# A change to a kernel

A Trainium2 kernel in raw Bass. Each change is traced through the code before it is run; then its result is given, and at the end why.

## The inputs

From the reference program:

~~~python
D_MODEL = 1024
BATCH = 1
SEQ = 256
DEPTH = 2
HEAD_DIM = 128
A_GROUPS = 4
A_GROUP_DIM = 128
A_WIDTH = A_GROUPS * A_GROUP_DIM
CHUNK = 128
NSA_HEADS = 8
NSA_KV_GROUPS = 2
NSA_WIDTH = NSA_HEADS * HEAD_DIM
NSA_KV_WIDTH = 3 * 2 * NSA_KV_GROUPS * HEAD_DIM
CMP_BLOCK = 32
CMP_STRIDE = 16
SLC_BLOCK = 64
N_SELECT = 16
WINDOW = 512
Q_BLOCK = 32
MEM_TOKENS = 256
MEM_HEADS = 4
MEM_WIDTH = MEM_HEADS * HEAD_DIM
ROPE_DIM = HEAD_DIM // 4
ROPE_THETA = 500000.0
EPS = 1e-6
NEG_INF = -1e30
FORCED_SCORE = 1e4
IN_SIZES = (A_WIDTH, A_WIDTH, A_WIDTH,
            NSA_WIDTH, NSA_WIDTH, NSA_HEADS * 3, NSA_KV_WIDTH,
            MEM_WIDTH, MEM_WIDTH,
            3 * D_MODEL)
D_IN = sum(IN_SIZES)
kernel_name = "hybrid_gmlp_nsa_memory_block"
_drawn_inputs = setup_inputs
def setup_inputs(seed: int = 0) -> dict:
    key = jax.random.key(seed)
    ks = jax.random.split(key, 24)
    f32 = jnp.float32
    def nrm(k, shape, scale):
        return jax.random.normal(k, shape, f32) * scale
    x = nrm(ks[0], (BATCH, SEQ, D_MODEL), 1.0)
    mem = nrm(ks[1], (BATCH, MEM_TOKENS, D_MODEL), 1.0)
    offsets = jax.random.randint(ks[2], (BATCH, 1), 0, 4096, dtype=jnp.int32)
    positions = offsets + jnp.arange(SEQ, dtype=jnp.int32)[None, :]
    return {
        "x": x,
        "mem": mem,
        "positions": positions,
        "norm_gain": 1.0 + nrm(ks[3], (DEPTH, D_MODEL), 0.05),
        "w_in": nrm(ks[4], (DEPTH, D_MODEL, D_IN), D_MODEL ** -0.5),
        "ln_v_gain": 1.0 + nrm(ks[5], (DEPTH, A_WIDTH), 0.05),
        "ln_v_bias": nrm(ks[6], (DEPTH, A_WIDTH), 0.02),
        "w_spatial": nrm(ks[7], (DEPTH, A_GROUPS, CHUNK, CHUNK), 0.5 * CHUNK ** -0.5),
        "b_spatial": 1.0 + nrm(ks[8], (DEPTH, A_GROUPS, CHUNK), 0.1),
        "cmp_pe_k": nrm(ks[9], (DEPTH, CMP_BLOCK, HEAD_DIM), 0.1),
        "cmp_w1_k": nrm(ks[10], (DEPTH, CMP_BLOCK, HEAD_DIM, HEAD_DIM), (CMP_BLOCK * HEAD_DIM) ** -0.5),
        "cmp_w2_k": nrm(ks[11], (DEPTH, HEAD_DIM, HEAD_DIM), HEAD_DIM ** -0.5),
        "cmp_pe_v": nrm(ks[12], (DEPTH, CMP_BLOCK, HEAD_DIM), 0.1),
        "cmp_w1_v": nrm(ks[13], (DEPTH, CMP_BLOCK, HEAD_DIM, HEAD_DIM), (CMP_BLOCK * HEAD_DIM) ** -0.5),
        "cmp_w2_v": nrm(ks[14], (DEPTH, HEAD_DIM, HEAD_DIM), HEAD_DIM ** -0.5),
        "mem_norm_gain": 1.0 + nrm(ks[15], (D_MODEL,), 0.05),
        "w_mem_kv": nrm(ks[16], (DEPTH, D_MODEL, 2 * MEM_WIDTH), D_MODEL ** -0.5),
        "w_branch_a": nrm(ks[17], (DEPTH, A_WIDTH, D_MODEL), A_WIDTH ** -0.5),
        "w_branch_b": nrm(ks[18], (DEPTH, NSA_WIDTH, D_MODEL), NSA_WIDTH ** -0.5),
        "w_branch_c": nrm(ks[19], (DEPTH, MEM_WIDTH, D_MODEL), MEM_WIDTH ** -0.5),
        "w_out": nrm(ks[20], (DEPTH, D_MODEL, D_MODEL), D_MODEL ** -0.5),
        "final_norm_gain": 1.0 + nrm(ks[21], (D_MODEL,), 0.05),
    }
def setup_inputs(seed=0):
    import zlib
    import numpy as np
    out = dict(_drawn_inputs(seed))
    spreads = {}
    factors = {'ln_v_gain': 7.064,
     'ln_v_bias': 28.478,
     'cmp_pe_k': 56.375,
     'cmp_pe_v': 4.681,
     'mem_norm_gain': 8.0,
     'cmp_w1_k': 2.865,
     'cmp_w2_k': 2.817}
    for name, (base, spread) in spreads.items():
        noise = np.random.default_rng([zlib.crc32(name.encode()), seed]).standard_normal(out[name].shape)
        drawn = base * np.exp(spread * noise) if base else spread * noise
        out[name] = __import__('jax').numpy.asarray(drawn.astype(out[name].dtype))
    for name, factor in factors.items():
        out[name] = (out[name] * factor).astype(out[name].dtype)
    return out
~~~

## The kernel

This version passes the check below. Parts that the changes do not touch are left out, as marked.

~~~python
from contextlib import ExitStack
import numpy as np
import concourse.bass as bass
from concourse import mybir
F32 = mybir.dt.float32
F32R = mybir.dt.float32r
I32 = mybir.dt.int32
ACT = mybir.ActivationFunctionType
ALU = mybir.AluOpType
AX = mybir.AxisListType
P = 128
D = 1024
S = 256
M = 256
DEPTH = 2
KT = D // P
HD = 128
# ... lines 18 to 21 left out
AW = 512
AG = 4
CB, CS = 32, 16
NCMP = 16
HALF = 16
ROT = 32
EPS = 1e-6
NEG = -1e30
SCALE = float(HD) ** -0.5
THETA = 500000.0
TWO_PI_HI = 6.28125
TWO_PI_MID = 0.0019350051879882812
TWO_PI_LO = 3.0199159819585e-07
INV_TWO_PI = 0.15915494309189535
ROUND = 12582912.0
PI_IN = 3.1415925
# ... lines 38 to 41 left out
BLOCKS = (["MK0", "MK1", "MV0", "MV1", "KC", "VC", "KS", "KW", "VS", "VW", "AV0", "AV1", "AU0", "AU1", "AZ0", "AZ1",
           "WK0", "WK1", "WV0", "WV1", "Q0", "Q1", "Q2", "Q3", "CQ0", "CQ1", "CZ0", "CZ1", "BZ0", "BZ1", "BZ2", "BZ3"]
          + [f"MG{i}" for i in range(12)] + [f"BR{i}" for i in range(8)] + [f"OUT{i}" for i in range(4)])
AT = {name: i for i, name in enumerate(BLOCKS)}
NB = len(BLOCKS)
NC = 2 * NB
KIND = ["".join(c for c in name if c.isalpha()) for name in BLOCKS]
TOKEN_MAJOR = ("MV", "VS", "VW", "AV", "OUT")
COPIED = ("MK", "MV", "KC", "VC", "KS", "KW", "VS", "VW", "AV", "AU", "Q", "CQ")
ROPED = ("KC", "KS", "KW", "Q")
# ... lines 52 to 55 left out
NU = len(UNITS)
FIRST_SLOT = AT["CZ0"]
PV_OF = {}
for _u, (_k, _h) in enumerate(UNITS):
    if _k == "mem" or (_k == "late" and _h % REP == REP - 1) or (_k == "early" and _h % REP == 2):
# ... lines 61 to 68 stand in the diff
BLK_HI = {AT["VS"]: 0, AT["AU0"]: 1}
CMP_DIAG = {AT["WV0"]: 0, AT["Q0"]: 1}
CMP_TANH = {AT["WV0"]: 0, AT["Q0"]: 1}
CMP_OUT = {AT["WV1"]: 0, AT["Q1"]: 1}
OA_HI = {AT["WV0"]: 0, AT["WV1"]: 1}
# ... lines 74 to 76 left out
for _n, _w in (("gain", KT), ("pe_k", CB), ("pe_v", CB), ("wg", KT * 24), ("w2_k", HD), ("w2_v", HD), ("ws", AG * P)):
# ... lines 78 to 80 left out
def trunk(nc, x, mem, positions, stream, par, rows, mem_gain, final_gain, rot_consts, out):
    ctx = ExitStack()
    with ctx:
        def sb(name, shape, dt=F32):
            return ctx.enter_context(nc.sbuf_tensor(name, shape, dt))
        def sem(name):
            return ctx.enter_context(nc.semaphore(name))
        def bank(name, width=512):
# ... lines 89 to 94 left out
        xs = sb("xs", [P, 2, D])
# ... lines 96 to 100 left out
        xn = gates[:, 0:8, :].rearrange("p a b -> p (a b)").rearrange("p (t d) -> p t d", t=2)
        mems = gates[:, 8:16, :].rearrange("p a b -> p (a b)").rearrange("p (t d) -> p t d", t=2)
# ... lines 103 to 125 left out
        rot = mix[0:ROT, 0:2, :].rearrange("p a n -> p (a n)")
        cosb = sb("cosb", [ROT, S])
        sinb = sb("sinb", [ROT, S])
        pos = zt[0:ROT, 0:S].bitcast(I32)
        rc = sb("rc", [ROT, 2])
        pars = sb("pars", [P, NPAR])
        lnb = sb("lnb", [P, 3, AW])
# ... lines 133 to 142 left out
        diag = sb("diag", [P, HD])
        hs = sb("hs", [P, 32])
        hst = sb("hst", [P, 32])
        sq = sb("sq", [P, 2, 4])
        ss = sb("ss", [P, 2])
        rstd = sb("rstd", [P, 2])
        minus_half = sb("minus_half", [P, 2])
# ... lines 150 to 153 left out
        sc = bank("sc", 1024)
# ... lines 155 to 159 left out
        raw_in = [sem(f"raw_in{i}") for i in range(RAW)]
        mem_in = [sem("mem_in0"), sem("mem_in1")]
        x_in, consts_in, pars_in, memory_in = map(sem, ("x_in", "consts_in", "pars_in", "memory_in"))
        memory_out, out_done = sem("memory_out"), sem("out_done")
        hi_done, lo_done, chunk_used = sem("hi_done"), sem("lo_done"), sem("chunk_used")
        consts = sem("consts")
        wsm = sem("wsm")
        angle, trig, tables, const_step, mean_sq = map(sem, ("angle", "trig", "tables", "const_step", "mean_sq"))
        summed, squares, rstd_ready, xn_ready = sem("summed"), sem("squares"), sem("rstd_ready"), sem("xn_ready")
        h_tr, h_hi_done, h_lo_done = sem("h_tr"), sem("h_hi_done"), sem("h_lo_done")
        copied, shuffled, roped, rope_step = sem("copied"), sem("shuffled"), sem("roped"), sem("rope_step")
        tanh_z, gated = sem("tanh_z"), sem("gated")
        tanh_m = sem("tanh_m")
        wg_split_hi, wg_split_lo = sem("wg_split_hi"), sem("wg_split_lo")
        g_mm, g_tanh, g_half, g_tr, g_ready = map(sem, ("g_mm", "g_tanh", "g_half", "g_tr", "g_ready"))
        v_stats, lstd_step, vn_scaled, vn_gained, vn_ready = map(
            sem, ("v_stats", "lstd_step", "vn_scaled", "vn_gained", "vn_ready"))
        ua_ready, mixed_a, oa_sum, oa_prod, oa_hi, oa_lo = map(
            sem, ("ua_ready", "mixed_a", "oa_sum", "oa_prod", "oa_hi", "oa_lo"))
        blk_ready, blk_hi, blk_lo = sem("blk_ready"), sem("blk_hi"), sem("blk_lo")
        diag_ready, cmp_sum, cmp_tanh, cmp_act, cmp_mm, cmp_ready = map(
            sem, ("diag_ready", "cmp_sum", "cmp_tanh", "cmp_act", "cmp_mm", "cmp_ready"))
        scores, maxed, expd, wstep, weighted = sem("scores"), sem("maxed"), sem("expd"), sem("wstep"), sem("weighted")
# ... lines 183 to 194 stand in the diff
            return l * N_ROPE + count_before(ROPED, AT[name]) + 1
        def n_gated(l, name):
            return l * N_GATED + count_before(GATED, AT[name]) + 1
        def wait_evacuated(eng, l, b):
# ... lines 199 to 206 left out
            if k in COPIED:
                eng.wait_ge(copied, n_copied(l, name))
            elif k in GATED:
                eng.wait_ge(gated, n_gated(l, name))
            elif k == "MG":
                eng.wait_ge(tanh_m, 12 * l + p - AT["MG0"] + 1)
            elif k == "BR":
                eng.wait_ge(mix_prod, 8 * l + p - AT["BR0"] + 1)
            else:
                eng.wait_ge(x_added, 4 * l + p - AT["OUT0"] + 1)
# ... lines 217 to 231 left out
        def copy_target(b):
            k, name = KIND[b], BLOCKS[b]
            i = int(name[len(k):] or 0)
            return {"MK": lambda: mk[:, 2 * i:2 * i + 2, :], "MV": lambda: mv[:, :, 256 * i:256 * i + 256],
                    "KC": lambda: kc, "VC": lambda: vc, "KS": lambda: key_view(P, 0), "KW": lambda: key_view(P, 1),
# ... lines 237 to 244 left out
        def rope_view(b):
            k = KIND[b]
            if k in ("KS", "KW"):
                t = key_view(ROT, 0 if k == "KS" else 1)
                r = rot.rearrange("p (g t n) -> p g t n", g=2, t=2)
                tab = [y[:, :].rearrange("p (t n) -> p t n", t=2).unsqueeze(1).to_broadcast([ROT, 2, 2, P])
                       for y in (cosb, sinb)]
                return t, r, *tab
# ... lines 253 to 258 stand in the diff
            def chunk(c):
                if c >= RAW:
                    sp.wait_ge(lo_done, c - RAW + 1)
                sp.dma_start(raw[:, c % RAW, :], stream[c]).then_inc(raw_in[c % RAW], 16)
            sp.dma_start(mems[:, 0, :], mem[0:P, :]).then_inc(mem_in[0], 16)
            for l in range(DEPTH):
                if l:
                    wait_block(sp, l - 1, AT["BR7"])
                    if l == 1:
                        sp.wait_ge(memory_out, 32)
                    sp.dma_start(o_hi[:, 0:KT, :].rearrange("p k m -> p (k m)").bitcast(F32), memory_hi).then_inc(memory_in, 16)
                    sp.dma_start(o_lo[:, 0:KT, :].rearrange("p k m -> p (k m)").bitcast(F32), memory_lo).then_inc(memory_in, 16)
                for i in range(NC):
                    if l == 0 and i == 4:
                        sp.dma_start(xs[:, :, :], x.rearrange("(t p) d -> p t d", p=P)).then_inc(x_in, 16)
                    if i == 4:
                        after(sp, cmp_ready, 2 * l)
                        after(sp, oa_sum, 2 * l)
                        after(sp, h_lo_done, KT * (l + 1) if l else 0)
                        sp.dma_start(pars[:, :], par[l]).then_inc(pars_in, 16)
                        sp.dma_start(lnb[:, :, :], rows[l:l + 1].to_broadcast([P, 3, AW])).then_inc(pars_in, 16)
                    chunk(l * NC + i)
                    if l == 0 and i == 6:
                        sp.wait_ge(h_lo_done, KT)
                        sp.wait_ge(h_hi_done, KT)
                        sp.dma_start(memory_hi, o_hi[:, 0:KT, :].rearrange("p k m -> p (k m)").bitcast(F32)).then_inc(memory_out, 16)
                        sp.dma_start(memory_lo, o_lo[:, 0:KT, :].rearrange("p k m -> p (k m)").bitcast(F32)).then_inc(memory_out, 16)
            sp.wait_ge(oa_sum, 2 * DEPTH)
# ... lines 287 to 293 stand in the diff
        @block.tensor
        def _(pe):
            def three(dst, a_hi, a_lo, b_hi, b_lo, first, last):
                pe.matmul(dst, a_hi, b_hi, start=first, stop=False, skip_group_check=True)
                pe.matmul(dst, a_lo, b_hi, start=False, stop=False, skip_group_check=True)
                return pe.matmul(dst, a_hi, b_lo, start=False, stop=last, skip_group_check=True)
            def transposes_in(n, src):
                if n == 0:
                    pe.wait_ge(consts, 2)
                banks = [sc[:, 0:512], sc[:, 512:1024], tr, tc]
# ... lines 304 to 311 left out
            def work(l, step, part):
                c = l * NC + 2 * step + part
                b, half = halves(step)[part]
# ... lines 315 to 321 left out
                if k in ("WK", "WV"):
# ... lines 323 to 326 left out
                    pair = 2 * (b - AT[k + "0"]) + half
# ... lines 328 to 360 left out
                mm.then_inc(chunk_used, 1)
# ... lines 362 to 380 left out
            def compress_sum(l, i):
                pe.wait_ge(diag_ready, 2 * l + i + 1)
# ... lines 383 to 386 left out
                pe.matmul(tr[:, 0:32], diag[:, :], fold[:, :], start=True, stop=True).then_inc(cmp_sum, 1)
# ... lines 388 to 397 left out
            def score(l, u):
                kind, h = UNITS[u]
                if u == 0:
                    pe.wait_ge(diag_ready, 2 * l + 2)
# ... lines 402 to 415 left out
                if kind == "late":
# ... lines 417 to 420 left out
                    pe.matmul(sc[:, 528:784], identr[:, :], neg[:, 0, NCMP:], start=False, stop=True).then_inc(scores, 1)
# ... lines 422 to 471 left out
            for l in range(DEPTH):
                if l == 0:
                    transposes_in(0, mems)
                else:
                    pe.wait_ge(memory_in, 32 * l)
                for b in range(NB):
                    if b == AT["MV1"]:
                        transposes_in(1 + l, xn)
                    if b == AT["WK0"]:
                        pe.wait_ge(blk_lo, 2 * l + 1)
                    if b == AT["WV0"]:
                        pe.wait_ge(blk_lo, 2 * l + 2)
# ... lines 484 to 489 stand in the diff
                            pe.wait_ge(mix_prod, 8 * l + b - AT["BR0"] - 1)
                        else:
                            pe.wait_ge(expd, NU * (l + 1))
                    if b == AT["OUT0"]:
                        pe.wait_ge(mix_lo, 8 * l + 4)
                    if b == AT["OUT1"]:
# ... lines 496 to 504 left out
                        compress_sum(l, 1)
                    if b == AT["Q1"]:
                        compress_out(l, 1)
                    if 0 <= s < NU:
# ... lines 509 to 517 stand in the diff
                    if b == AT["AU0"]:
                        turn_gates(l)
                    if 1 <= s <= NU:
                        turn(l, s - 1)
        @block.scalar
        def _(act):
            def split(c):
                if c >= DEPTH * NC:
                    return
                act.wait_ge(raw_in[c % RAW], 16 * (c // RAW + 1))
                if c >= SPL:
                    act.wait_ge(chunk_used, c - SPL + 1)
                act.activation(w_hi[:, c % SPL, :], raw[:, c % RAW, :], ACT.Copy).then_inc(hi_done, 1)
            def square(n, src):
                if n == 1:
                    act.wait_ge(x_in, 16)
                    act.wait_ge(xn_ready, 2)
                for t in range(2):
                    if n == 0:
                        act.wait_ge(mem_in[t], 16)
                    act.activation(xn[:, t, :], src[:, t, :], ACT.Square,
                                   accum_out=sq[:, t, 0:1]).then_inc(squares, 1)
            def square_part(l, i):
# ... lines 541 to 547 stand in the diff
                banks = [sc[:, 0:512], sc[:, 512:1024], tr, tc]
                if n >= 2:
                    wait_block(act, n - 2, AT["OUT3"])
                for k in range(KT):
                    act.wait_ge(h_tr, 4 * n + k // 2 + 1)
                    act.activation(hi[:, k, :], banks[k // 2][:, 256 * (k % 2):256 * (k % 2) + 256], ACT.Copy,
                                   scale=gain[:, k:k + 1]).then_inc(h_hi_done, 1)
            def first_half(l, b):
                k = KIND[b]
                if k in COPIED:
                    wait_block(act, l, b)
                    if k == "MK" or k == "MV":
                        after(act, pv_done, NPV * l)
                    scale = SCALE if k in ("Q", "CQ") else 1.0
                    act.activation(copy_target(b), bank_view(b), ACT.Copy, scale=scale)\
                       .then_inc(copied, 1)
                elif k in GATED:
                    wait_block(act, l, b)
                    after(act, gated, l * N_GATED + count_before(GATED, b))
                    act.activation(zt[:, :], pj[b % 2][:, :], ACT.Tanh, scale=0.5).then_inc(tanh_z, 1)
# ... lines 568 to 573 left out
            def exps(l, u):
# ... lines 575 to 577 left out
                if kind == "mem":
                    pm = probs_mem()
                    for t in range(2):
                        ins = act.activation(pm[:, t, :], sc[:, 256 * t:256 * t + 256], ACT.Exp,
                                             bias=negmax[:, 0, t:t + 1], accum_out=sums[:, 0, t:t + 1])
                elif kind == "late":
                    act.activation(probs[:, 0, 0:NCMP], sc[:, 0:NCMP], ACT.Exp, bias=negmax[:, 0, 0:1],
                                   accum_out=sums[:, 0, 0:1])
                    for br in range(2):
                        a = NCMP + P * br
                        ins = act.activation(probs[:, :, a:a + P], sc2[:, :, a:a + P], ACT.Exp,
                                             bias=negmax[:, 0, br + 1:br + 2], accum_out=sums[:, 0, br + 1:br + 2])
                else:
                    for j in range(2):
                        for i, (a, e) in enumerate(((0, NCMP), (NCMP, NCMP + P), (NCMP + P, NCMP + 2 * P))):
                            ins = act.activation(probs[:, j, a:e], sc[:, 512 * j + a:512 * j + e], ACT.Exp,
                                                 bias=negmax[:, j, i:i + 1], accum_out=sums[:, j, i:i + 1])
                ins.then_inc(expd, 1)
            def copy_turned(l, u):
# ... lines 597 to 600 left out
                if kind == "mem":
                    act.activation(pt[:, 0:2, 0:256], tr[:, :].rearrange("p (k n) -> p k n", k=2),
                                   ACT.Copy).then_inc(pt_ready, 1)
# ... lines 604 to 612 left out
                act.activation(dst, trv, ACT.Copy)
                act.activation(ptc[:, P * hh:P * (hh + n)], tc[0:NCMP, P * hh:P * (hh + n)],
                               ACT.Copy).then_inc(pt_ready, 1)
            def out_hi(l, u):
                i = PV_OF[u]
                act.wait_ge(o_prod, l * NPV + i + 1)
                act.activation(out_place(o_hi, u), out_source(u), ACT.Copy).then_inc(ob_hi, 1)
            def mix_high(l, i):
                act.wait_ge(mix_add, 2 * (8 * l + i + 1))
                act.activation(h_hi[:, i, :], mix[:, 0, :], ACT.Copy).then_inc(mix_hi, 1)
            act.dma_start(mems[:, 1, :], mem[P:2 * P, :]).then_inc(mem_in[1], 16)
            act.dma_start(mgain[:, :], mem_gain).then_inc(consts_in, 16)
            act.wait_ge(const_step, 5)
            act.activation(sums[:, 0, 0:2], minus_half[:, :], ACT.Square)
            act.dma_start(rc[:, :], rot_consts).then_inc(consts_in, 16)
            act.dma_start(pos, positions.to_broadcast([ROT, S])).then_inc(consts_in, 16)
            act.wait_ge(consts, 1)
            square(0, mems)
            split(0)
            split(1)
            act.wait_ge(consts_in, 48)
# ... lines 634 to 647 stand in the diff
                    if b > 0:
                        first_half(l, b - 1)
                    if b == AT["MV1"]:
                        norm_hi(1 + l, h_hi, pars[:, PAR["gain"]])
                    if b == AT["MV0"]:
                        act.wait_ge(pars_in, 32 * (l + 1))
                        after(act, g_mm, l)
                        act.activation(wg_hi[:, :], pars[:, PAR["wg"]], ACT.Copy).then_inc(wg_split_hi, 1)
                    if b == AT["AV1"]:
                        act.wait_ge(g_mm, l + 1)
                        act.activation(gt, tr[0:24, 0:S], ACT.Tanh, scale=0.5).then_inc(g_tanh, 1)
                    if b == AT["AU1"]:
                        act.wait_ge(g_tr, l + 1)
                        act.activation(bgate[:, :, :], tc[:, 0:48].rearrange("p (t n) -> p t n", t=2),
                                       ACT.Copy).then_inc(g_ready, 1)
                    if b in BLK_HI:
                        i = BLK_HI[b]
                        act.wait_ge(blk_ready, 6 * l + 3 * i + 3)
                        if l == 0 and i == 0:
# ... lines 667 to 679 stand in the diff
                        act.wait_ge(cmp_sum, 2 * l + i + 1)
                        act.activation(hst[:, :], tr[:, 0:32], ACT.Tanh, scale=0.5).then_inc(cmp_tanh, 1)
                    if b in CMP_OUT:
                        i = CMP_OUT[b]
                        act.wait_ge(cmp_mm, 2 * l + i + 1)
                        if i == 0:
                            act.activation(keys[:, :, 0:NCMP], tc[:, 0:32].rearrange("p (g n) -> p g n", g=2),
                                           ACT.Copy, scale=0.5).then_inc(cmp_ready, 1)
                        else:
                            act.activation(vcmp[:, :], tc[0:NCMP, 0:256], ACT.Copy, scale=0.5).then_inc(cmp_ready, 1)
                    if b in OA_HI:
                        t = OA_HI[b]
                        act.wait_ge(oa_prod, 2 * l + t + 1)
                        act.activation(o_hi[:, 0:4, P * t:P * t + P], oa_view(t), ACT.Copy).then_inc(oa_hi, 1)
                    if 0 <= s < NU:
                        exps(l, s)
                    if s - 2 in PV_OF:
# ... lines 697 to 708 stand in the diff
            def split(c):
                if c >= DEPTH * NC:
                    return
                dve.wait_ge(hi_done, c + 1)
                if c >= SPL:
                    dve.wait_ge(chunk_used, c - SPL + 1)
                dve.tensor_tensor(w_lo[:, c % SPL, :], raw[:, c % RAW, :], w_hi[:, c % SPL, :].bitcast(F32),
                                  ALU.subtract).then_inc(lo_done, 1)
            def normalise(n, src, dst):
                for t in range(2):
                    dve.wait_ge(rstd_ready, 2 * n + t + 1)
# ... lines 720 to 729 stand in the diff
                    dve.wait_ge(h_hi_done, KT * n + k - k % 2 + 2)
                    dve.scalar_tensor_tensor(lo[:, k, :], banks[k // 2][:, 256 * (k % 2):256 * (k % 2) + 256],
                                             gain[:, k:k + 1], hi[:, k, :].bitcast(F32), ALU.mult,
                                             ALU.subtract).then_inc(h_lo_done, 1)
            def shuffle(l, b):
# ... lines 735 to 740 stand in the diff
                k = KIND[b]
                i = b - AT[k + "0"]
                dve.wait_ge(tanh_z, l * N_GATED + count_before(GATED, b) + 1)
                if k == "AZ":
                    dst = ot[:, :]
                    after(dve, ob_lo, NPV * l)
                    after(dve, ob_hi, NPV * l)
                    after(dve, ua_ready, 2 * l + i)
                else:
                    dst = {"CZ": zc, "BZ": zb}[k][:, 2 * i:2 * i + 2, :].rearrange("p a n -> p (a n)")
                dve.scalar_tensor_tensor(dst, zt[:, :], 1.0, pj[b % 2][:, :], ALU.add, ALU.mult).then_inc(gated, 1)
                if k == "AZ":
# ... lines 753 to 755 left out
                    dve.scalar_tensor_tensor(u2, ot[:, :], 0.25, u2, ALU.mult, ALU.mult).then_inc(ua_ready, 1)
# ... lines 757 to 763 left out
            def layernorm_scale(l):
                dve.wait_ge(v_stats, 4 * l + 4)
                dve.wait_ge(lstd_step, 2 * l + 2)
                for t in range(2):
                    dve.tensor_scalar(vn[:, t, :], vn[:, t, :], mvar[:, t, 0:1], lstd[:, t:t + 1], ALU.subtract,
                                      ALU.mult).then_inc(vn_scaled, 1)
            def mix_products(l, i):
                b = AT["BR0"] + i
                wait_block(dve, l, b)
                dve.wait_ge(tanh_m, 12 * (l + 1))
                after(dve, mix_lo, 8 * l + i)
                after(dve, mix_hi, 8 * l + i)
                for br in range(2):
                    dve.scalar_tensor_tensor(mix[:, br, :], gates[:, KT * br + i, :], 1.0,
                                             pj[b % 2][:, 256 * br:256 * br + 256], ALU.add, ALU.mult)
                a = 512 * (b % 2)
                dve.scalar_tensor_tensor(mix[:, 2, :], gates[:, 2 * KT + i, :], 1.0, sc[:, a:a + 256],
                                         ALU.add, ALU.mult).then_inc(mix_prod, 1)
            def add_out(l, i):
                b = AT["OUT0"] + i
                wait_block(dve, l, b)
                xv = xs[:, :, 256 * i:256 * i + 256]
                dve.tensor_tensor(xv, pj[b % 2][:, :].rearrange("p (t n) -> p t n", t=2), xv, ALU.add)\
                   .then_inc(x_added, 1)
            def maxima(l, u):
# ... lines 789 to 795 left out
                elif kind == "late":
                    dve.tensor_reduce(negmax[:, 0, 0:1], sc[:, 0:NCMP], AX.X, ALU.max, negate=True).then_inc(maxed, 1)
                    dve.tensor_reduce(negmax[:, 0, 1:3],
                                      sc2[:, :, NCMP:NCMP + 2 * P].rearrange("p j (b n) -> p b j n", b=2),
                                      AX.XY, ALU.max, negate=True).then_inc(maxed, 1)
                else:
                    dve.tensor_reduce(negmax[:, :, 0:1], sc2[:, :, 0:NCMP], AX.X, ALU.max,
                                      negate=True).then_inc(maxed, 1)
                    dve.tensor_reduce(negmax[:, :, 1:3],
                                      sc2[:, :, NCMP:NCMP + 2 * P].rearrange("p j (b n) -> p j b n", b=2),
                                      AX.X, ALU.max, negate=True).then_inc(maxed, 1)
            def weigh(l, u):
# ... lines 808 to 810 left out
                if kind == "mem":
# ... lines 812 to 814 left out
                    for t in range(2):
                        ins = dve.tensor_scalar(pm[:, t, :], pm[:, t, :], weight[:, 0, t:t + 1], None, ALU.mult)
                    ins.then_inc(weighted, 1)
# ... lines 818 to 823 left out
                dve.tensor_tensor(weight[:, 0:m, :], weight[:, 0:m, :],
                                  bgate[:, tile, 3 * h:3 * h + 3 * m].rearrange("p (m n) -> p m n", m=m),
                                  ALU.mult).then_inc(wstep, 1)
                dve.wait_ge(wstep, n + 2)
                for j in range(m):
                    dve.scalar_tensor_tensor(probs[:, j, 0:NCMP], probs[:, j, 0:NCMP], weight[:, j, 0:1],
                                             keep[:, tile, :], ALU.mult, ALU.mult)
                    for br in range(2):
                        a = NCMP + P * br
                        v = probs[:, :, a:a + P] if late else probs[:, j, a:a + P]
                        ins = dve.tensor_scalar(v, v, weight[:, j, br + 1:br + 2], None, ALU.mult)
                ins.then_inc(weighted, 1)
            def out_product(l, u):
                kind, h = UNITS[u]
                i = PV_OF[u]
                dve.wait_ge(pv_done, l * NPV + i + 1)
                after(dve, ob_lo, l * NPV + i)
                after(dve, ob_hi, l * NPV + i)
                if kind == "mem":
                    dve.wait_ge(gated, n_gated(l, "CZ1"))
                    dve.scalar_tensor_tensor(ot[:, 0:256], pv[:, 0:256], 0.25, zc[:, h, :], ALU.mult, ALU.mult)\
                       .then_inc(o_prod, 1)
                    return
                dve.wait_ge(gated, n_gated(l, "BZ3"))
                g = h // REP
                t = 1 if kind == "late" else 0
                dve.scalar_tensor_tensor(ot[:, :].rearrange("p (h n) -> p h n", h=REP),
# ... lines 851 to 856 stand in the diff
            split(1)
# ... lines 858 to 885 stand in the diff
                    s = b - FIRST_SLOT
                    if b == AT["OUT0"]:
                        mix_products(l, 7)
# ... lines 889 to 905 stand in the diff
                        shuffle(l, b - 1)
                    if b > 0 and KIND[b - 1] in GATED:
# ... lines 908 to 915 stand in the diff
                                          ALU.subtract).then_inc(wg_split_lo, 1)
                    if b == AT["AV1"]:
                        dve.wait_ge(g_tanh, l + 1)
                        dve.tensor_scalar(gt, gt, 0.5, 0.5, ALU.mult, ALU.add).then_inc(g_half, 1)
# ... lines 920 to 923 left out
                    if b in (AT["WK1"], AT["WV0"]):
# ... lines 925 to 927 left out
                        after(dve, oa_prod, 2 * l + t)
                        dve.tensor_tensor(ot[:, :], (mi, pv)[t][:, :], lnb[:, 2, :], ALU.add).then_inc(oa_sum, 1)
                    if b in CMP_TANH:
                        i = CMP_TANH[b]
                        dve.wait_ge(cmp_tanh, 2 * l + i + 1)
                        after(dve, cmp_mm, 2 * l + i)
# ... lines 934 to 958 stand in the diff
                pool.wait_ge(shuffled, i + 1)
                pool.tensor_tensor(r, r, si, ALU.mult).then_inc(rope_step, 1)
                pool.tensor_tensor(t, t, co, ALU.mult).then_inc(rope_step, 1)
                pool.wait_ge(rope_step, 2 * i + 2)
                pool.tensor_tensor(t, t, r, ALU.add).then_inc(roped, 1)
            def make_blocks(l, i):
                if i == 0:
                    pool.wait_ge(roped, n_roped(l, "KC"))
# ... lines 967 to 972 left out
                for part in range(2):
                    for g in range(GROUPS):
                        ins = pool.tensor_tensor(blk[:, CS * part:CS * part + CS, g, 0:NCMP - 1],
                                                 src[:, :, g, part:part + NCMP - 1],
                                                 pe_[:, CS * part:CS * part + CS].unsqueeze(2)
                                                 .to_broadcast([P, CS, NCMP - 1]), ALU.add)
                    ins.then_inc(blk_ready, 1)
                pool.memset(blk[:, :, :, NCMP - 1:NCMP], 0.0).then_inc(blk_ready, 1)
            def split_blocks(l, i):
                pool.wait_ge(blk_hi, 2 * l + i + 1)
                pool.tensor_tensor(o_lo[:, 4 * i:4 * i + 4, :].rearrange("p a b -> p (a b)"),
                                   blk.rearrange("p l g n -> p (l g n)"),
                                   o_hi[:, 4 * i:4 * i + 4, :].rearrange("p a b -> p (a b)").bitcast(F32),
                                   ALU.subtract).then_inc(blk_lo, 1)
# ... lines 987 to 990 left out
            pool.memset(minus_half[:, :], -0.5).then_inc(const_step, 1)
            pool.memset(sq[:, :, :], 0.0).then_inc(consts, 1)
# ... lines 993 to 1019 left out
            for l in range(DEPTH):
                for b in range(NB):
                    s = b - FIRST_SLOT
                    if b == AT["MK0"]:
                        inverse_root(1 + l)
                        pool.wait_ge(pars_in, 32 * (l + 1))
# ... lines 1026 to 1028 left out
                    if b > 0 and KIND[b - 1] in ROPED:
                        if l == 0 and KIND[b - 1] == "KC":
                            pool.wait_ge(tables, 2)
# ... lines 1032 to 1038 left out
                    if b == AT["AU0"]:
# ... lines 1040 to 1045 left out
                        pool.tensor_tensor(lstd[:, :], lstd[:, :], minus_half[:, :], ALU.pow).then_inc(lstd_step, 1)
# ... lines 1047 to 1055 left out
                    if b in (AT["WK1"], AT["WV0"]):
                        t = 0 if b == AT["WK1"] else 1
                        pool.wait_ge(oa_sum, 2 * l + t + 1)
                        pool.tensor_tensor(oa_view(t), ot[:, :].rearrange("p (g n) -> p g n", g=AG), oa_view(t),
                                           ALU.mult).then_inc(oa_prod, 1)
                    if b in OA_HI:
# ... lines 1062 to 1064 left out
                        pool.tensor_tensor(o_lo[:, 0:4, P * t:P * t + P], oa_view(t),
                                           o_hi[:, 0:4, P * t:P * t + P].bitcast(F32), ALU.subtract).then_inc(oa_lo, 1)
                    if s - 2 in PV_OF:
                        u = s - 2
                        pool.wait_ge(ob_hi, l * NPV + PV_OF[u] + 1)
                        pool.tensor_tensor(out_place(o_lo, u), out_source(u), out_place(o_hi, u).bitcast(F32),
                                           ALU.subtract).then_inc(ob_lo, 1)
                    if 1 <= b - AT["BR0"] <= 8:
                        i = b - AT["BR0"] - 1
                        n = 8 * l + i
                        pool.wait_ge(mix_prod, n + 1)
                        pool.tensor_tensor(mix[:, 0, :], mix[:, 0, :], mix[:, 1, :], ALU.add).then_inc(mix_add, 1)
                        pool.wait_ge(mix_add, 2 * n + 1)
                        pool.tensor_tensor(mix[:, 0, :], mix[:, 0, :], mix[:, 2, :], ALU.add).then_inc(mix_add, 1)
# ... lines 1079 to 1084 stand in the diff
    branch = np.concatenate([a["w_branch_a"], a["w_branch_b"], a["w_branch_c"]], axis=1)
    kv0 = 3 * AW + 2 * D + 24
    cq0 = kv0 + 6 * GROUPS * HD
    start = {"AU": 0, "AV": AW, "AZ": 2 * AW, "Q": 3 * AW, "BZ": 3 * AW + D, "CQ": cq0, "CZ": cq0 + AW,
             "MG": cq0 + 2 * AW}
    for i, k in enumerate(("KC", "VC", "KS", "VS", "KW", "VW")):
        start[k] = kv0 + i * GROUPS * HD
    stream = np.empty((DEPTH, NC, P, CW), np.float32)
    for l in range(DEPTH):
        for step in range(NB):
            for part, (b, half) in enumerate(halves(step)):
# ... lines 1096 to 1100 left out
                elif k == "BR":
                    w = branch[l, D * half:D * half + D, P * i:P * i + P]
# ... lines 1103 to 1146 left out
~~~

## The check

Each version is built for the chip and then run in the instruction-level simulator with its race detector on. The run must end, and the outputs must be finite and agree with the reference within bounds. A version can fail by a data race, a semaphore race, a deadlock, NaN or inf, wrong values, a read of memory that it has not written, or a refusal by the build. The simulator fills memory that was never written with NaN and refuses most reads of bytes that still belong to an earlier tile.

## Change 1, to the kernel above

~~~diff
--- before.py
+++ after.py
@@ -61,8 +61,9 @@
         PV_OF[_u] = len(PV_OF)
 NPV = len(PV_OF)
 def halves(b):
-    if b in (AT["OUT0"], AT["OUT1"]):
-        return [(AT["OUT0"], b - AT["OUT0"]), (AT["OUT1"], b - AT["OUT0"])]
+    for pair in (AT["BR0"], AT["OUT0"]):
+        if b in (pair, pair + 1):
+            return [(pair, b - pair), (pair + 1, b - pair)]
     return [(b, 0), (b, 1)]
 def count_before(kinds, b):
     return sum(k in kinds for k in KIND[:b])
@@ -183,12 +184,12 @@
         turned, pt_ready, pv_done, o_prod, ob_hi, ob_lo = map(
             sem, ("turned", "pt_ready", "pv_done", "o_prod", "ob_hi", "ob_lo"))
         mix_prod, mix_add, mix_hi, mix_lo = sem("mix_prod"), sem("mix_add"), sem("mix_hi"), sem("mix_lo")
-        x_added, fin = sem("x_added"), sem("fin")
+        x_added, gained, fin = sem("x_added"), sem("gained"), [sem("fin0"), sem("fin1")]
         def after(eng, s, n):
             if n > 0:
                 eng.wait_ge(s, n)
         def wait_block(eng, l, b):
-            eng.wait_ge(chunk_used, l * NC + (2 * b + 3 if b == AT["OUT0"] else 2 * b + 2))
+            eng.wait_ge(chunk_used, l * NC + (2 * b + 3 if b in (AT["BR0"], AT["OUT0"]) else 2 * b + 2))
         def n_copied(l, name):
             return l * N_COPY + count_before(COPIED, AT[name]) + 1
         def n_roped(l, name):
@@ -253,6 +254,11 @@
             t = copy_target(b)[0:ROT]
             r = rot.rearrange("p (a n) -> p a n", a=2)
             return t, r, *[y[:, :].unsqueeze(1).to_broadcast([ROT, 2, S]) for y in (cosb, sinb)]
+        def gain_part(eng, i):
+            a = 256 * i
+            eng.wait_ge(x_added, 4 * (DEPTH - 1) + i + 1)
+            gain = lnb[:, 0:2, :].rearrange("p a n -> p (a n)")[:, a:a + 256].unsqueeze(1).to_broadcast([P, 2, 256])
+            eng.tensor_tensor(xn[:, :, a:a + 256], xs[:, :, a:a + 256], gain, ALU.mult).then_inc(gained, 1)
         block = ctx.enter_context(nc.Block())
         @block.sync
         def _(sp):
@@ -287,7 +293,7 @@
             sp.dma_start(lnb[:, 0:2, :].rearrange("p a n -> p (a n)"),
                          final_gain.to_broadcast([P, D])).then_inc(pars_in, 16)
             for t in range(2):
-                sp.wait_ge(fin, t + 1)
+                sp.wait_ge(fin[t], 1)
                 sp.dma_start(out[t * P:(t + 1) * P, :], xn[:, t, :]).then_inc(out_done, 16)
             sp.wait_ge(memory_out, 32)
             sp.wait_ge(out_done, 32)
@@ -484,6 +490,11 @@
                     if b == AT["BR0"]:
                         pe.wait_ge(oa_lo, 2 * (l + 1))
                         pe.wait_ge(oa_hi, 2 * (l + 1))
+                        pe.wait_ge(ob_lo, NPV * (l + 1) - 1)
+                        pe.wait_ge(ob_hi, NPV * (l + 1) - 1)
+                    if b == AT["BR1"]:
+                        pe.wait_ge(ob_lo, NPV * (l + 1))
+                        pe.wait_ge(ob_hi, NPV * (l + 1))
                     s = b - FIRST_SLOT
                     if KIND[b] == "BR":
                         if b - AT["BR0"] >= 2:
@@ -509,9 +520,6 @@
                         score(l, s)
                     if s >= 2 and s - 2 in PV_OF:
                         values(l, s - 2)
-                    if b == AT["BR0"]:
-                        pe.wait_ge(ob_lo, NPV * (l + 1))
-                        pe.wait_ge(ob_hi, NPV * (l + 1))
                     work(l, b, 1)
                     if b == AT["AV0"]:
                         branch_gates(l)
@@ -541,7 +549,7 @@
                 act.wait_ge(x_added, 4 * l + i + 1)
                 a = 256 * i
                 for t in range(2):
-                    ins = act.activation(xn[:, t, a:a + 256], xs[:, t, a:a + 256], ACT.Square,
+                    ins = act.activation(mems[:, t, a:a + 256], xs[:, t, a:a + 256], ACT.Square,
                                          accum_out=sq[:, t, i:i + 1])
                 ins.then_inc(squares, 1)
             def norm_hi(n, hi, gain):
@@ -634,14 +642,18 @@
             norm_hi(0, o_hi, mgain)
             for c in range(2, LEAD):
                 split(c)
-            square(1, xs)
-            act.wait_ge(angle, 10)
-            act.activation(rot[:, 0:S], sinb[:, :], ACT.Sin)
-            act.activation(rot[:, S:2 * S], cosb[:, :], ACT.Sin).then_inc(trig, 1)
             for l in range(DEPTH):
                 for b in range(NB):
                     c = l * NC + 2 * b
                     s = b - FIRST_SLOT
+                    if b in CMP_DIAG:
+                        i = CMP_DIAG[b]
+                        wait_block(act, l, b - 1)
+                        after(act, cmp_sum, 2 * l + i)
+                        for j in range(4):
+                            ins = act.activation(diag[32 * j:32 * j + 32, :],
+                                                 sc[32 * j:32 * j + 32, 512 * i + P * j:512 * i + P * j + P], ACT.Copy)
+                        ins.then_inc(diag_ready, 1)
                     split(c + LEAD)
                     if 2 <= s < NU + 2:
                         copy_turned(l, s - 2)
@@ -667,13 +679,6 @@
                             act.wait_ge(memory_out, 32)
                         act.activation(o_hi[:, 4 * i:4 * i + 4, :].rearrange("p a b -> p (a b)"),
                                        blk.rearrange("p l g n -> p (l g n)"), ACT.Copy).then_inc(blk_hi, 1)
-                    if b in CMP_DIAG:
-                        i = CMP_DIAG[b]
-                        after(act, cmp_sum, 2 * l + i)
-                        for j in range(4):
-                            ins = act.activation(diag[32 * j:32 * j + 32, :],
-                                                 sc[32 * j:32 * j + 32, 512 * i + P * j:512 * i + P * j + P], ACT.Copy)
-                        ins.then_inc(diag_ready, 1)
                     split(c + LEAD + 1)
                     if b in CMP_TANH:
                         i = CMP_TANH[b]
@@ -697,12 +702,21 @@
                         out_hi(l, s - 2)
                     if 1 <= b - AT["BR0"] <= 8:
                         mix_high(l, b - AT["BR0"] - 1)
+                    if l == 0 and b == AT["MK0"]:
+                        square(1, xs)
+                    if l == 0 and b == AT["MV0"]:
+                        act.wait_ge(angle, 10)
+                        act.activation(rot[:, 0:S], sinb[:, :], ACT.Sin)
+                        act.activation(rot[:, S:2 * S], cosb[:, :], ACT.Sin).then_inc(trig, 1)
                     if b == AT["OUT2"]:
                         square_part(l, 0)
                         square_part(l, 1)
                     if b == AT["OUT3"]:
                         square_part(l, 2)
                 square_part(l, 3)
+            act.wait_ge(gained, 4)
+            act.wait_ge(rstd_ready, 2 * (DEPTH + 2))
+            act.activation(xn[:, 1, :], xn[:, 1, :], ACT.Copy, scale=rstd[:, 1:2]).then_inc(fin[1], 1)
         @block.vector
         def _(dve):
             swap = [(i + HALF) % ROT for i in range(ROT)]
@@ -720,10 +734,14 @@
                     dve.tensor_scalar(dst[:, t, :], src[:, t, :], rstd[:, t:t + 1], None, ALU.mult)\
                        .then_inc(xn_ready, 1)
             def row_sums(n):
-                for t in range(2):
-                    dve.wait_ge(squares, 2 * n + t + 1 if n < 2 else 4 * n)
-                    after(dve, rstd_ready, 2 * n)
-                    dve.tensor_reduce(ss[:, t:t + 1], sq[:, t, :], AX.X, ALU.add).then_inc(summed, 1)
+                if n == 0:
+                    for t in range(2):
+                        dve.wait_ge(squares, t + 1)
+                        dve.tensor_reduce(ss[:, t:t + 1], sq[:, t, :], AX.X, ALU.add).then_inc(summed, 1)
+                    return
+                dve.wait_ge(squares, 4 * n)
+                dve.wait_ge(rstd_ready, 2 * n)
+                dve.tensor_reduce(ss[:, :], sq[:, :, :], AX.X, ALU.add).then_inc(summed, 2)
             def norm_lo(n, hi, lo, gain):
                 banks = [sc[:, 0:512], sc[:, 512:1024], tr, tc]
                 for k in range(KT):
@@ -735,6 +753,8 @@
                 i = l * N_ROPE + count_before(ROPED, b)
                 dve.wait_ge(copied, n_copied(l, BLOCKS[b]))
                 after(dve, roped, i)
+                if i == 0:
+                    dve.wait_ge(tables, 2)
                 t, r, _, _ = rope_view(b)
                 dve.stream_shuffle(r, t, swap).then_inc(shuffled, 1)
             def gate(l, b):
@@ -851,6 +871,29 @@
                                          pv[:, :].rearrange("p (h n) -> p h n", h=REP), 0.25,
                                          zb[:, REP * g:REP * g + REP, P * t:P * t + P], ALU.mult, ALU.mult)\
                    .then_inc(o_prod, 1)
+            def reduce_angles():
+                ang, turns = rot[:, 0:S], rot[:, S:2 * S]
+                dve.wait_ge(consts_in, 48)
+                dve.tensor_copy(cosb[:, :], pos).then_inc(angle, 1)
+                dve.wait_ge(angle, 1)
+                dve.tensor_scalar(ang, cosb[:, :], rc[:, 0:1], None, ALU.mult).then_inc(angle, 1)
+                dve.wait_ge(angle, 2)
+                dve.tensor_scalar(turns, ang, INV_TWO_PI, ROUND, ALU.mult, ALU.add).then_inc(angle, 1)
+                dve.wait_ge(angle, 3)
+                dve.tensor_scalar(turns, turns, ROUND, None, ALU.subtract).then_inc(angle, 1)
+                for i, part in enumerate((TWO_PI_HI, TWO_PI_MID, TWO_PI_LO)):
+                    dve.wait_ge(angle, 4 + i)
+                    dve.scalar_tensor_tensor(ang, turns, -part, ang, ALU.mult, ALU.add).then_inc(angle, 1)
+                dve.wait_ge(angle, 7)
+                dve.tensor_scalar(sinb[:, :], ang, PI_IN, -PI_IN, ALU.min, ALU.max).then_inc(angle, 1)
+                dve.wait_ge(angle, 8)
+                dve.scalar_tensor_tensor(cosb[:, :], sinb[:, :], -1.0, sinb[:, :], ALU.mult, ALU.max).then_inc(angle, 1)
+                dve.wait_ge(angle, 9)
+                dve.tensor_scalar(cosb[:, :], cosb[:, :], -1.0, float(np.pi / 2), ALU.mult, ALU.add).then_inc(angle, 1)
+            def rope_tables():
+                dve.wait_ge(trig, 1)
+                dve.tensor_copy(cosb[:, :], rot[:, S:2 * S]).then_inc(tables, 1)
+                dve.tensor_scalar(sinb[:, :], rot[:, 0:S], rc[:, 1:2], None, ALU.mult).then_inc(tables, 1)
             row_sums(0)
             normalise(0, mems, mems)
             split(0)
@@ -858,28 +901,6 @@
             norm_lo(0, o_hi, o_lo, mgain)
             for c in range(2, LEAD):
                 split(c)
-            row_sums(1)
-            ang, turns = rot[:, 0:S], rot[:, S:2 * S]
-            dve.wait_ge(consts_in, 48)
-            dve.tensor_copy(cosb[:, :], pos).then_inc(angle, 1)
-            dve.wait_ge(angle, 1)
-            dve.tensor_scalar(ang, cosb[:, :], rc[:, 0:1], None, ALU.mult).then_inc(angle, 1)
-            dve.wait_ge(angle, 2)
-            dve.tensor_scalar(turns, ang, INV_TWO_PI, ROUND, ALU.mult, ALU.add).then_inc(angle, 1)
-            dve.wait_ge(angle, 3)
-            dve.tensor_scalar(turns, turns, ROUND, None, ALU.subtract).then_inc(angle, 1)
-            for i, part in enumerate((TWO_PI_HI, TWO_PI_MID, TWO_PI_LO)):
-                dve.wait_ge(angle, 4 + i)
-                dve.scalar_tensor_tensor(ang, turns, -part, ang, ALU.mult, ALU.add).then_inc(angle, 1)
-            dve.wait_ge(angle, 7)
-            dve.tensor_scalar(sinb[:, :], ang, PI_IN, -PI_IN, ALU.min, ALU.max).then_inc(angle, 1)
-            dve.wait_ge(angle, 8)
-            dve.scalar_tensor_tensor(cosb[:, :], sinb[:, :], -1.0, sinb[:, :], ALU.mult, ALU.max).then_inc(angle, 1)
-            dve.wait_ge(angle, 9)
-            dve.tensor_scalar(cosb[:, :], cosb[:, :], -1.0, float(np.pi / 2), ALU.mult, ALU.add).then_inc(angle, 1)
-            dve.wait_ge(trig, 1)
-            dve.tensor_copy(cosb[:, :], rot[:, S:2 * S]).then_inc(tables, 1)
-            dve.tensor_scalar(sinb[:, :], rot[:, 0:S], rc[:, 1:2], None, ALU.mult).then_inc(tables, 1)
             for l in range(DEPTH):
                 for b in range(NB):
                     c = l * NC + 2 * b
@@ -889,17 +910,23 @@
                     split(c + LEAD)
                     if b == AT["MK0"] and l:
                         row_sums(1 + l)
+                    if l == 0 and b == AT["KC"]:
+                        rope_tables()
                     if b == AT["MK1"]:
                         normalise(1 + l, xs, xn)
                     if b == AT["MV1"]:
                         norm_lo(1 + l, h_hi, h_lo, pars[:, PAR["gain"]])
                     if 1 <= s <= NU:
                         weigh(l, s - 1)
-                    if 1 <= b - AT["BR0"] < 8:
+                    if 2 <= b - AT["BR0"] < 8:
                         mix_products(l, b - AT["BR0"] - 1)
                     if 2 <= b - AT["OUT0"]:
                         add_out(l, b - AT["OUT0"] - 1)
+                    if b == AT["OUT1"]:
+                        add_out(l, 0)
                     split(c + LEAD + 1)
+                    if b == AT["BR1"]:
+                        mix_products(l, 0)
                     if 0 <= s < NU:
                         maxima(l, s)
                     if b > 0 and KIND[b - 1] in ROPED:
@@ -908,8 +935,10 @@
                         gate(l, b - 1)
                     if s - 2 in PV_OF:
                         out_product(l, s - 2)
-                    if b == AT["OUT1"]:
-                        add_out(l, 0)
+                    if l == 0 and b == AT["MK0"]:
+                        row_sums(1)
+                    if l == 0 and b == AT["MK1"]:
+                        reduce_angles()
                     if b == AT["KC"]:
                         dve.wait_ge(wg_split_hi, l + 1)
                         dve.tensor_tensor(wg_lo[:, :], pars[:, PAR["wg"]], wg_hi[:, :].bitcast(F32),
@@ -934,25 +963,23 @@
                         dve.scalar_tensor_tensor(hs[:, :], hst[:, :], 1.0, tr[:, 0:32], ALU.add, ALU.mult)\
                            .then_inc(cmp_act, 1)
                 add_out(l, 3)
+            dve.wait_ge(pars_in, 32 * DEPTH + 16)
+            gain_part(dve, 3)
             row_sums(DEPTH + 1)
-            dve.wait_ge(pars_in, 32 * DEPTH + 16)
-            for t in range(2):
-                dve.wait_ge(rstd_ready, 2 * (DEPTH + 1) + t + 1)
-                dve.scalar_tensor_tensor(xn[:, t, :], xs[:, t, :], rstd[:, t:t + 1],
-                                         lnb[:, 0:2, :].rearrange("p a n -> p (a n)"), ALU.mult, ALU.mult)\
-                   .then_inc(fin, 1)
+            dve.wait_ge(gained, 4)
+            dve.wait_ge(rstd_ready, 2 * (DEPTH + 2))
+            dve.tensor_scalar(xn[:, 0, :], xn[:, 0, :], rstd[:, 0:1], None, ALU.mult).then_inc(fin[0], 1)
         @block.gpsimd
         def _(pool):
             def inverse_root(n):
-                for t in range(2):
-                    i = 2 * n + t
-                    pool.wait_ge(summed, i + 1)
+                for t, e in ((0, 1), (1, 2)) if n == 0 else ((0, 2),):
+                    pool.wait_ge(summed, 2 * n + e)
                     after(pool, xn_ready, 2 * n)
-                    pool.tensor_scalar(ss[:, t:t + 1], ss[:, t:t + 1], 1.0 / D, EPS, ALU.mult, ALU.add)\
-                        .then_inc(mean_sq, 1)
-                    pool.wait_ge(mean_sq, i + 1)
-                    pool.tensor_tensor(rstd[:, t:t + 1], ss[:, t:t + 1], minus_half[:, t:t + 1], ALU.pow)\
-                        .then_inc(rstd_ready, 1)
+                    pool.tensor_scalar(ss[:, t:e], ss[:, t:e], 1.0 / D, EPS, ALU.mult, ALU.add)\
+                        .then_inc(mean_sq, e - t)
+                    pool.wait_ge(mean_sq, 2 * n + e)
+                    pool.tensor_tensor(rstd[:, t:e], ss[:, t:e], minus_half[:, t:e], ALU.pow)\
+                        .then_inc(rstd_ready, e - t)
             def rope(l, b):
                 i = l * N_ROPE + count_before(ROPED, b)
                 t, r, co, si = rope_view(b)
@@ -1079,6 +1106,9 @@
                         pool.wait_ge(mix_hi, n + 1)
                         pool.tensor_tensor(h_lo[:, i, :], mix[:, 0, :], h_hi[:, i, :].bitcast(F32),
                                            ALU.subtract).then_inc(mix_lo, 1)
+            pool.wait_ge(pars_in, 32 * DEPTH + 16)
+            for i in range(3):
+                gain_part(pool, i)
             inverse_root(DEPTH + 1)
 def lay_out(a):
     w_in, w_kv, w1k, w1v = a["w_in"], a["w_mem_kv"], a["cmp_w1_k"], a["cmp_w1_v"]
~~~

### Trace

1. Hunks in order.
- `halves`: BR0 and BR1 are now interleaved as OUT0 and OUT1 were.
- Semaphores `gained`, `fin[0]`, `fin[1]`; `wait_block` gives BR0 the count 2b+3.
- `gain_part`: xn = xs × final gain, 256 columns, either engine.
- SP waits `fin[t]`.
- PE: the `ob_lo`/`ob_hi` waits move to the start of BR0 (NPV−1) and BR1 (NPV).
- `square_part` scratch goes from xn to mems.
- ACT: `square(1, xs)` and the Sin pair move into MK0 and MV0; the diag copy moves ahead of `split`; a final scale of xn[:, 1] is added.
- DVE: `row_sums` is one reduce for n ≥ 1; the angle code moves to MK1, the tables to KC; `shuffle` waits on `tables`; mix_products 0 and add_out 0 are re-placed; new tail.
- Pool: `inverse_root` is two columns wide for n ≥ 1; three `gain_part` calls.

2. Pairing. BR0 has index 44, so step 44 is [(BR0,0),(BR1,0)] and step 45 is [(BR0,1),(BR1,1)]. Chunks are 88, 89, 90, 91. BR0 ends after chunk 90, count 91 = 2·44+3; BR1 ends at count 92 = 2·45+2. `wait_block` gives these. `lay_out` calls the same `halves`, so the stream agrees.

3. PSUM for the pair. BR0 owns pj[0] and sc from column 0; BR1 owns pj[1] and sc from 512. These are different banks, so one block's start matmul cannot clear the other's written bits. BR1's half 0 now enters pj[1] one chunk earlier, when MG11 (43, odd) may not be evacuated. Does the guard travel with it? That line of `work` is left out; the printed `b, half = halves(step)[part]` gives the block, and OUT1 already runs in this manner. The sc guard `pe.wait_ge(expd, NU * (l + 1))` stands at step BR0, before both parts.

4. Deadlock there? ACT evacuates MG11 in iteration BR0 after `split(88 + LEAD)`, which waits for chunk_used 89 + LEAD − SPL. With LEAD no larger than SPL that needs at most chunk 88, PE's part 0. Part 0 does not need MG11's evacuation, so the loop opens. LEAD and SPL are left out.

5. The ob waits. Half 0 covers branch rows 0..1023: the A part and the first four NSA heads; half 1 covers the rest. Formerly step BR0 part 0 ran before any full ob wait, and it read the same half 0; it now has at least NPV−1. Both half 1 products stand in step BR1, after the full NPV. Could PE wait for work it has yet to issue? `values` for the last unit comes in step MG11 or, if the unit list is one longer, in step BR0; NPV−1 excludes the last product and BR1 is after either. No cycle.

6. DVE at BR1 runs split(90+LEAD), split(91+LEAD), then mix_products 0, waiting for 91. PE's step BR1 needs no `mix_prod`; BR2 needs `mix_prod` 8l+1, produced in DVE iteration BR1. At BR2, mix_products 1 waits for `mix_lo` 8l+1 from Pool iteration BR1 and ACT's mix_high 0. Its bank count is 92. At BR3 PE wants 2, produced at BR2. At OUT1, add_out 0 wants count 107, PE's part 0 of OUT1, whose inputs come from OUT0's iterations. This closes.

7. Start of layer 0. The removed preamble held waits on x_in, angle, trig and tables. The chain is now: SP loads x before chunk 4; ACT ends MK0 with squares 3 and 4 (after xn_ready 2, so row_sums(0) has read sq); DVE ends MK0 with `squares >= 4`, `rstd_ready >= 2`, and adds 2 to `summed`; Pool inverse_root(1) waits for `summed` 4, takes `mean_sq` to 4 and `rstd_ready` to 4; DVE normalise at MK1 wants 3 and 4. Each wait points to an earlier item in another queue.

8. Angles. DVE ends MK1 with ten increments (1, 2, 3, 4, 5–7, 8, 9, 10). ACT at the end of MV0 waits for 10, writes rot, raises trig. DVE at KC waits for trig, writes cosb and sinb. Shuffle of KC at iteration VC would overwrite rot; `if i == 0: dve.wait_ge(tables, 2)` closes that, and Pool also waits on `tables`. pos lies in zt, whose first Tanh is for AZ0, later on ACT, which has passed angle 10. Whether another name shares mix or zt before KC is left out.

9. Diag copy. `wait_block(act, l, b - 1)` requires WK1 (count 36) or WV1 (40) before reading bank 0 or 1 of sc, so the read no longer depends on a split's wait. For i = 1, cmp_sum 2l+1 was already awaited by the Tanh at WV0. The chunks that PE needs are split earlier, and no cycle appears.

10. Norm counts. Squares: 2, 4, 8, 12; row_sums(2) and (3) wait for 8 and 12. `rstd_ready` totals 2, 4, 6, 8; the tail waits for 2·(2+2) = 8. `inverse_root(3)` waits for xn_ready 6, all earlier readers of rstd. An increment of 2 on one compute instruction: the Trainium skill speaks of compute semaphores rising by 1, but a step of two meets every threshold here. The shapes [P,2,4] to [P,2] are plain.

11. Tail overlap. xn is gates[0:8], mems gates[8:16]. Does a square or product land on gates still read by mix_products? mix_products 7 stands before add_out 0 on DVE, whose queue the skill calls strict FIFO; both writers wait for x_added, and Pool itself waited for `mix_prod` 8l+8. The squares write mems while gain parts write xn, so no bytes are shared. In layer 0 the squares touch mems after PE has long used it.

12. `gained`: Pool gives three and DVE one; both waits ask for 4, the total, so no subset meets them. xn[:, 0] goes to DVE, xn[:, 1] to ACT, each raising its own `fin[t]`. lnb's gain DMA is the fifth on pars_in: 32·2+16 = 80, the full sum. Pool and DVE both wait for it. ACT's Copy with a [P,1] scale is the form norm_hi uses.

13. Weighing. No fault follows from the printed lines. The riskiest access is PE's early write of BR1 half 0 into pj[1], resting on the per-block evacuation wait and step 4; next is the rot reuse, closed by `dve.wait_ge(tables, 2)`. The forecast is a pass, with residual risk in the left-out aliases and in LEAD against SPL.

Verdict before the run: it passes the check (chance of passing: 82 in 100).

### Result

The version passed the check.

## Why change 1 passed

A near version failed with a data race:

~~~text
PsumBankConflict: PSUM bank conflict (core 0): Activation READ(sc) and the earlier PE WRITE(sc) both use PSUM bank 2, partitions 0-31, and nothing orders them: the earlier instruction is PE instruction #858 and engine Activation is only synchronized with PE instructions through #852.
Prior Instruction I-1456 :  PE Matmult out=[dt.float32@sc_set:[[1024, 128], [1, 512]]] in=[dt.float32r@w_lo_set+3584:[[4096, 128], [1, 512]], dt.float32r@o_hi_set+896:[[4096, 128], [1, 128]]] start_tensor_calc=False stop_tensor_calc=True tile_size=(128, 128) tile_position=(0, 0)  update:S[chunk_used]++1
[cut]
~~~

From that version to this one:

~~~diff
--- before.py
+++ after.py
@@ -649,4 +649,5 @@
                     if b in CMP_DIAG:
                         i = CMP_DIAG[b]
+                        wait_block(act, l, b - 1)
                         after(act, cmp_sum, 2 * l + i)
                         for j in range(4):
~~~

The weakest place is the diag copy, which now runs before `split(c + LEAD)`. In the old order ACT reached the read of `sc` only after that call's `act.wait_ge(chunk_used, c - SPL + 1)`; the next call, `split(c + LEAD + 1)`, stood after the copy. ACT gets no other bank wait there: the block before WV0 is WK1, the one before Q0 is WV1, and neither kind is in COPIED, so `first_half` adds none.

`wait_block(act, l, b - 1)` replaces it: 2·17+2 = 36 for WK1 and 2·19+2 = 40 for WV1, plus l·NC.

The near version lacks only that line. Its message names an Activation read of `sc` against a PE write at column 0 of `sc`, where the i = 0 copy begins. The `w_lo` operand starts at 3584 in a row of 4096. A BR chunk is 1024 × 128 values, 1024 per partition, so this is the second part of slot 3 of 4; chunk 35, WK1's last, has 35 mod 4 = 3. The write likely belongs to it. It is PE #858, it increments `chunk_used`, and ACT was synchronized only through #852.

The message gives the rule. The Trainium skill's PSUM page agrees: a TensorE write and a ScalarE access on one bank and quadrant at once raise `PSUM_COLLISION`. A chip run was not run.

The trace in hindsight. The forecast was right. Step 9 decided it: it saw that the read "no longer depends on a split's wait" and closed it with `wait_block`, counts 36 and 40, which recount correctly. One detail of step 7 is false: the removed preamble raised `tables` and did not wait on it; the rest of that step does not depend on this. Step 13 ranked another access as riskiest, while the near run shows the diag copy to be the fragile one. Step 3 rested on a left-out evacuation line, step 4 on unprinted LEAD and SPL, step 5 on an unprinted unit list, and step 8 on left-out aliases. The simulator's pass settles those doubts for this run, including the increment of 2 in step 10, but not for the chip.

To carry over. When a PSUM read is moved ahead of a call that also contains a wait on the matmul counter, check that the read has its own wait for the last chunk written to that bank.
